# A change to a kernel

A Trainium2 kernel in raw Bass. Each change is traced through the code before it is run; then its result is given, and at the end why.

## The inputs

From the reference program:

~~~python
D_MODEL = 1024
BATCH = 1
SEQ = 512
DEPTH = 2
N_MEM = 256
RMS_EPS = 1e-6
N_SUBNORMS = 6
ML_HEADS = 4
ML_QK_DIM = D_MODEL // 2 // ML_HEADS
ML_V_DIM = D_MODEL // ML_HEADS
ML_CHUNK = 64
ML_GATE_CAP = 15.0
ML_IN_WIDTH = 2 * ML_HEADS * ML_QK_DIM + 2 * D_MODEL + 2 * ML_HEADS
SB_HEADS = 16
SB_HEAD_DIM = D_MODEL // SB_HEADS
SB_BLOCK = 128
XA_HEADS = 4
XA_HEAD_DIM = D_MODEL // XA_HEADS
D_FF = -(-8 * D_MODEL // (3 * 256)) * 256
N_ML_LAYERS = (DEPTH + 1) // 2
N_SB_LAYERS = DEPTH // 2
DEPTH_2 = 1
N_META = 16
HGRN_HEAD_V = 128
HGRN_WIDTH = D_MODEL // 2
HGRN_HEADS = HGRN_WIDTH // HGRN_HEAD_V
HGRN_EXPAND = 128
HGRN_KDIM = HGRN_HEADS * HGRN_EXPAND
CHUNK = 64
POOL_WINDOWS = (2, 4, 8, 16)
POOL_GROUPS = len(POOL_WINDOWS)
POOL_WIDTH = D_MODEL // 2
POOL_GROUP_DIM = POOL_WIDTH // POOL_GROUPS
D_FF_2 = 2816
CONV_WIDTH = 3
EPS = 1e-6
LOG_FLOOR = 1e-30
SPLITS = (HGRN_KDIM, HGRN_KDIM, HGRN_WIDTH, HGRN_WIDTH, POOL_WIDTH, D_MODEL, D_MODEL)
def setup_inputs(seed=0):
    out = dict(first_inputs(seed))
    for name, value in second_inputs(seed + 1).items():
        if name != "x":
            out[name + "_2"] = value
    return out
def setup_inputs(seed=0):
    import zlib
    import numpy as np
    out = dict(_drawn_inputs(seed))
    spreads = {}
    factors = {'ml_head_gain': 2.762,
     'meta_tokens_2': 2.862,
     'mix_norm_post_2': 3.044,
     'hgrn_out_norm_2': 5.481,
     'pool_scale_2': 4.024,
     'ffn_norm_post_2': 3.34,
     'ffn_conv_b_2': 8.0}
    for name, (base, spread) in spreads.items():
        noise = np.random.default_rng([zlib.crc32(name.encode()), seed]).standard_normal(out[name].shape)
        drawn = base * np.exp(spread * noise) if base else spread * noise
        out[name] = __import__('jax').numpy.asarray(drawn.astype(out[name].dtype))
    for name, factor in factors.items():
        out[name] = (out[name] * factor).astype(out[name].dtype)
    return out
~~~

## The kernel

This version passes the check below. Parts that the changes do not touch are left out, as marked.

~~~python
from contextlib import ExitStack
import numpy as np
import concourse.bass as bass
from concourse import mybir
from concourse.alu_op_type import AluOpType as ALU
F32 = mybir.dt.float32
F32R = mybir.dt.float32r
I32 = mybir.dt.int32
ACT = mybir.ActivationFunctionType
AX = mybir.AxisListType
P = 128
D = 1024
DT = D // P
S = 512
META = 16
N = S + META
# ... lines 17 to 23 left out
SB_H, SB_D = 16, 64
# ... lines 25 to 30 left out
LAND = 6
# ... lines 32 to 41 left out
UNIT = {}
_at = 0
for _n, _w in (("ml_q", 4), ("ml_k", 4), ("ml_og", 8), ("ml_v", 8), ("ml_out", 8),
               ("xa_k0", 8), ("xa_v0", 8), ("xa_q0", 8), ("xa_o0", 8), ("up0", 2 * FT), ("down0", 8 * DOWN_UNITS),
               ("sb_q", 8), ("sb_k", 8), ("sb_v", 8), ("sb_out", 8),
               ("xa_k1", 8), ("xa_v1", 8), ("xa_q1", 8), ("xa_o1", 8), ("up1", 2 * FT), ("down1", 8 * DOWN_UNITS),
               ("mix_in", 20), ("mix_gates", 16), ("mix_branch", 8), ("mix_out", 8), ("up2", 2 * FT), ("down2", 8 * DOWN_UNITS)):
    UNIT[_n] = _at
    _at += _w
UNITS = _at
class Signal:
    def __init__(self, sem):
        self.sem, self.n = sem, 0
    def up(self, by=1):
        self.n += by
        return self.sem, by
    def now(self):
        return self.sem, self.n
    def at(self, n):
        return self.sem, n
class Map:
    def __init__(self, nc):
        self.nc = nc
        self.at = -(-nc.sbuf_base // 64) * 64
    def place(self, name, shape, dt=F32, over=None):
        size = 4 * int(np.prod(shape[1:]))
        at = self.at if over is None else over
        if over is None:
# ... lines 70 to 81 left out
def shape_constants():
    c = np.zeros((P, CONST_ALL), np.float32)
    s, t = np.arange(P)[:, None], np.arange(P)[None, :]
    put = lambda name, v: c.__setitem__((slice(None), slice(*CONST[name])), v)
# ... lines 86 to 104 left out
XS = slice(META, N)
# ... lines 106 to 122 left out
X_HALVES = {p + 1: [({5: 0, 6: G0}.get(p, META), CUT), (CUT, N)] for p in LAST}
def counts(by_halves, whole, halved):
    at, before = 0, []
# ... lines 126 to 137 left out
def build(nc, units, xT, memT, vecs_d, gates_w, gates_b, pool_w, conv_d, consts_d, masks_d, out):
    assert units.shape[0] == UNITS
    ctx = ExitStack()
    with ctx:
        pe, act, dve, pool, sp = nc.tensor, nc.scalar, nc.vector, nc.gpsimd, nc.sync
        m = Map(nc)
        sb = m.place
        sem = lambda name: Signal(ctx.enter_context(nc.semaphore(name)))
        x = sb("x", [P, DT, N])
        y_wide = m.at
        u_hi = sb("u_hi", [P, DT, N], F32R)
        u_lo = sb("u_lo", [P, DT, N], F32R)
        y_ffn = sb("y_ffn", [P, DT, N], F32, over=y_wide)[:, :, META:]
        land_at = m.at
        w_land = sb("w_land", [P, LAND, UT * P])
        w_lo = sb("w_lo", [P, LAND, UT * P], F32R, over=land_at)
# ... lines 154 to 185 left out
        def halves(name, at, *shape):
            assert at + int(np.prod(shape)) <= ARENA
            v = sb(name, [P, *shape], F32R, over=arena_at + 4 * at)
            return v[(slice(None),) * (1 + len(shape))]
# ... lines 190 to 199 left out
        const = lambda name: consts[:, slice(*CONST[name])]
# ... lines 201 to 214 left out
        gw_hi, gw_lo = (halves(f"gw{n}", 21504 + n * DT * 36, DT, 36) for n in range(2))
        rows = tmp
        ig, lf = rows[0:4, 0, 0:S], rows[0:4, 1, 0:S]
        w1, w2 = rows[0:4, 2, 0:S], rows[0:4, 3, 0:S]
        floor_rows = rows[32:36, 3, 0:S]
        ml_w = area(4096, 2, SPAN)
        ml_h = area(22528, 4, S)
        den = [acc[:, 0:S], rstd_y[:, 0:S]]
        y_mix = area(0, 8, S)
        mem_in = area(4096, DT, MEM)
        m_hi, m_lo = halves("m_hi", 6144, DT, MEM), halves("m_lo", 8192, DT, MEM)
        rstd_m, m_sum, m_sq = tmp[:, 3, 0:MEM], tmp[:, 2, 0:MEM], tmp[:, 0:2, 0:MEM]
        xa_k_hi, xa_v_hi, xa_q_hi = (halves(*a_) for a_ in (("xa_k_hi", 10240, DT, MEM), ("xa_v_hi", 12288, 2, D), ("xa_q_hi", 14336, 8, S)))
        xa_k_lo, xa_v_lo, xa_q_lo = (halves(*a_) for a_ in (("xa_k_lo", 18432, DT, MEM), ("xa_v_lo", 20480, 2, D), ("xa_q_lo", 6144, 8, S)))
        xa_kT, xa_v, xa_qT = area(18432, DT, MEM), area(20480, 2, D), area(6144, 8, S)
        Pn, pT_hi, pT_lo = area(4096, 8, MEM), halves("xa_pT_hi", 0, 4, S), halves("xa_pT_lo", 2048, 4, S)
        mx, sm = tmp[:, 0, 0:8], tmp[:, 1, 0:8]
        sb_qT, sb_kT = area(0, 8, S), area(4096, 8, S)
        sb_v = area(12288, 4, D)
        sp_ = area(16384, 2, SPAN)
        aT_of = lambda h, i: area((18944, 10752)[i % 2] if h == 0 else 20224, SPAN)
        sp_hi, sp_lo = halves("sp_hi", 8192, 2, SPAN), halves("sp_lo", 16384, 2, SPAN)
# ... lines 237 to 244 stand in the diff
        scores = lambda h, part: flat[:, 3 * 512 * h + SB_PS_PART[part][0]:3 * 512 * h + SB_PS_PART[part][1]]
        block = lambda h, b, skip=0: flat[:, 3 * 512 * h + SB_PS[b] + skip:3 * 512 * h + SB_PS[b] + S - b * P]
        HN = HG_H * N
        b_hi, b_lo = halves("b_hi", 2 * HN, DT, N), halves("b_lo", 4 * HN, DT, N)
        proj = area(0, 20, N)
        f, vp, q_hg, iT, g_hg = (proj[:, 4 * n:4 * n + 4, :] for n in range(5))
        mix_dst = lambda o: (f, q_hg, iT, vp, g_hg)[o // 4][:, o % 4, :] if o < 20 else gate_ahead(o - 20)
        flat_hn = lambda n: area(n * HN, HN)
        kT_hg, aT_hg, low_f = area(5 * HN, 4, N), area(6 * HN, 4, N), area(6 * HN, HN)
        work = 7 * HN
        masks = area(work, len(LEVELS), P).bitcast(I32)
        late = ARENA - N - 4 * META - 4 * P
        reset, inv = area(late, N), area(late + N, 4, META)
        pool_w_sb = area(late + N + 4 * META, 4, P)
        bufs, _a = {}, work + 896
        for name, size in (("e0", 1024), ("e1", 1024), ("a0", 1024), ("a1", 1024), ("sc", 1024), ("state", 512),
                           ("i_tok", 512), ("k_tok", 512)):
            bufs[name] = area(_a, size)
            _a += size
        o_hg = sq[:, :, :].rearrange("p a n -> p (a n)")[:, 0:1024]
        ee, ac = [bufs["e0"], bufs["e1"]], [bufs["a0"], bufs["a1"]]
        sc, state, i_tok, k_tok = (bufs[n] for n in ("sc", "state", "i_tok", "k_tok"))
        lb, lb1, gam = small[:, 0, :], small[:, 1, :], small[:, 2, :]
        decay_all = small[:, 2:4, :].rearrange("p a b -> p (a b)")
        low = vecs[:, len(VEC) * DT + 4 * HALF_VEC["lower"]:len(VEC) * DT + 4 * HALF_VEC["lower"] + 4]
        sg = area(7 * HN, 16, N)
        gate_ahead = lambda o: (area(_a, N), area(_a + N, N), acc, rstd_y)[o]
        assert _a + 2 * N <= late
        y_mix2 = area(2 * DT * N, DT, N)
        landed = [sem(f"unit_landed{j}") for j in range(LAND)]
        unit_hi, unit_lo, unit_done = sem("unit_hi"), sem("unit_lo"), sem("unit_multiplied")
        x_loaded = [sem(f"x_loaded{n}") for n in range(DT // 2)]
        vecs_loaded, consts_loaded, gates_loaded, mem_loaded, mix_loaded, stored = (
            sem(n) for n in ("vecs_loaded", "consts_loaded", "gates_loaded", "mem_loaded", "mix_loaded", "out_stored"))
        full = [sem(f"bank{b}_full") for b in range(8)]
        emptied = [sem(f"bank{b}_emptied") for b in range(8)]
        act_own, dve_own, pool_own = sem("act_own"), sem("dve_own"), sem("pool_own")
        eps_set = sem("eps_set")
        x_new, u_hi_at, u_lo_at, x_sq, x_sum, rstd_at = (sem(n) for n in ("x_new", "u_hi", "u_lo", "x_squared", "x_summed", "rstd"))
        y_sum, rstd_y_at, y_sq = sem("y_summed"), sem("rstd_y"), sem("y_squared")
        mem_hi_at, mem_lo_at, mem_sq_at, mem_sum_at, rstd_m_at = (sem(n) for n in ("mem_hi", "mem_lo", "mem_squared", "mem_summed", "rstd_mem"))
        o_hi_at, o_lo_at = sem("mixed_hi"), sem("mixed_lo")
        ml_gate_v, ml_gate_s, ml_gw_hi, ml_gw_lo = (sem(n) for n in ("ml_gate_dve", "ml_gate_act", "ml_gw_hi", "ml_gw_lo"))
        ml_og_at, ml_arg, ml_exp, ml_s, ml_sq, ml_r, ml_scaled = (
            sem(n) for n in ("ml_og", "ml_args", "ml_decays", "ml_weights", "ml_num_squared", "ml_h_rstd", "ml_h_scaled"))
# ... lines 290 to 297 stand in the diff
            sem(n) for n in ("hg_qk", "hg_i", "hg_args", "hg_exp_k", "hg_exp_q", "hg_keys", "hg_queries", "hg_scores", "hg_i_tok",
                             "hg_k_tok", "hg_state", "hg_ends", "hg_o", "hg_o_squared", "hg_rstd", "hg_normed"))
        sg_at, z_at, b_hi_at, b_lo_at, gate_scaled = (sem(n) for n in ("sg", "z", "branch_hi", "branch_lo", "gate_scaled"))
        holder = {}
        ready_at, emptied_at, emptied_by, banks_at = {}, {}, {}, {}
        def holds(name, banks, ready):
            s = emptied[banks[0]]
            s.n += 1
            ready_at[name], emptied_at[name], emptied_by[name], banks_at[name] = ready, (s.sem, s.n), (s.sem, 1), banks
            for b in banks:
                holder[b] = emptied_at[name]
        def u_rhs(k, c0, c1):
            return u_hi[:, k, c0:c1], u_lo[:, k, c0:c1]
        def xo_rhs(k, c0, c1):
            return xa_q_hi[:, k, c0 - META:c1 - META], xa_q_lo[:, k, c0 - META:c1 - META]
        def m_rhs(k, c0, c1):
            return m_hi[:, k, c0:c1], m_lo[:, k, c0:c1]
        def hid_rhs(k, c0, c1):
            return hid_hi[:, k, c0:c1], hid_lo[:, k, c0:c1]
        def hid_cols(k, c0, c1):
            return hid_rhs(k, c0 - META, c1 - META)
        def b_rhs(k, c0, c1):
            return b_hi[:, k, c0:c1], b_lo[:, k, c0:c1]
        def u_tok(k, b):
            cols = slice(META + b * P, META + (b + 1) * P)
            return u_hi[:, k, cols], u_lo[:, k, cols]
# ... lines 324 to 331 left out
        def tensor_engine():
# ... lines 333 to 341 left out
            def tile(u, q, k, rhs, parts, banks, first, last, at=0):
                await_weights(u, q // (UT // 2))
                hi = w_hi[:, u % RING, q * P:(q + 1) * P]
                lo = w_lo[:, u % LAND, q * P:(q + 1) * P]
# ... lines 346 to 350 left out
            def output(name, o, outs, rhs, parts, banks, arrive=None):
                await_empty(banks)
                tiles = outs[o]
                for n, (uj, q, k) in enumerate(tiles):
                    if arrive and n in arrive:
                        pe.wait_ge(*arrive[n])
                    ins = tile(UNIT[name] + uj, q, k, rhs, parts, banks, n == 0, n == len(tiles) - 1)
                    if not any(t[0] == uj for t in tiles[n + 1:]) and not any(t[0] == uj for ts in outs[o + 1:o + 2] for t in ts):
                        ins.then_inc(*unit_done.up())
                holds((name, o), banks, unit_done.at(UNIT[name] + tiles[-1][0] + 1))
            def outputs(name, outs, rhs, parts, banks_of, first=0, last=None):
                for o in range(first, len(outs) if last is None else last):
# ... lines 363 to 368 left out
            def last_outputs(p, name, outs, rhs, banks_of, other_bank):
                first = DT - LAST[p]
                for h, (c0, c1) in enumerate(Y_HALVES[p]):
                    for o in range(first, DT):
# ... lines 373 to 375 left out
                        for n, (uj, q, k) in enumerate(tiles):
                            ins = tile(UNIT[name] + uj, q, k, rhs, [(c0, c1)], [bank], n == 0, n == len(tiles) - 1)
# ... lines 378 to 383 left out
                        holds((name, o, h), [bank], unit_done.at(UNIT[name] + tiles[-1][0] + 1) if h else full[bank].now())
# ... lines 385 to 387 left out
            def half_head(n, name, banks_of, abreast, part_of=None):
                parts, (early, all_) = part_of or (lambda o: PRE[n][1]), abreast
# ... lines 390 to 394 left out
                def half_tile(o, h, k):
# ... lines 396 to 398 left out
                    return tile(UNIT[name] + o, k, k, u_rhs, [part], [bank], k == 0, k == UT - 1, at)
                for h in range(2):
                    side_by_side = all_ if h else early
                    for k in range(UT):
                        pe.wait_ge(*u_lo_at.at(step(n, k, h)))
                        for o in range(side_by_side):
# ... lines 405 to 407 left out
                            if h and k == UT - 1:
                                ins.then_inc(*unit_done.up())
                                holds((name, o), banks_of(o), unit_done.at(UNIT[name] + o + 1))
                        if h == 0 and k == (3 if LAST[n - 1] == 2 else 4):
                            half_mean(n - 1, 1)
                    if h == 0:
                        for o in range(early, all_):
                            for k in range(UT):
                                half_tile(o, h, k)
            def norm_mean(n):
                pe.wait_ge(*x_sum.at(summed(n, 7)))
                mean(("x", n), acc, PRE[n][1], X_MEAN.get(n, 6))
            def head(n, name, banks_of, abreast, part_of=None):
# ... lines 421 to 423 left out
                for k in range(UT):
                    pe.wait_ge(*u_lo_at.at(step(n, k)))
                    if k < UT - 2:
                        for o in range(abreast):
                            tile(UNIT[name] + o, k, k, u_rhs, parts(o), banks_of(o), k == 0, False)
                for o in range(abreast):
                    for k in range(UT - 2, UT):
                        ins = tile(UNIT[name] + o, k, k, u_rhs, parts(o), banks_of(o), False, k == UT - 1)
                    ins.then_inc(*unit_done.up())
                    holds((name, o), banks_of(o), unit_done.at(UNIT[name] + o + 1))
            def by_token(name, u_, n_blocks, between=(), bank=None):
                between, bank = dict(between), bank or (lambda g, b: n_blocks * g + b)
                for g in range(2):
                    for b in range(n_blocks):
                        await_empty([bank(g, b)])
                    for j in range(4):
                        u = UNIT[name] + 4 * g + j
                        for kk in range(2):
                            await_weights(u, kk)
                            k, cols = 2 * j + kk, slice(kk * 4 * P, (kk + 1) * 4 * P)
                            for b in range(n_blocks):
                                u_h, u_l = u_(k, b)
                                for n, (a_, w_) in enumerate(((u_h, w_hi[:, u % RING]), (u_l, w_hi[:, u % RING]), (u_h, w_lo[:, u % LAND]))):
# ... lines 447 to 452 left out
                    for b in range(n_blocks):
                        holds((name, g, b), [bank(g, b)], unit_done.at(UNIT[name] + 4 * g + 4))
# ... lines 455 to 463 left out
            def mlstm():
# ... lines 465 to 472 left out
                for k in range(DT):
                    for n, (g_, u_) in enumerate(((gw_hi, u_hi), (gw_hi, u_lo), (gw_lo, u_hi))):
                        ins = pe.matmul(ps[0:36, 4, :], g_[:, k, :], u_[:, k, XS], start=k == 0 and n == 0, stop=k == DT - 1 and n == 2)
                ins.then_inc(*full[4].up())
                holds("ml_gates", [4], full[4].now())
                columns("ml", rstd[:, XS], 4, 5)
                outputs("ml_og", SQUARE, u_rhs, ONE, four)
                def broadcast(h):
# ... lines 481 to 487 left out
                    cols = slice(h * P, (h + 1) * P)
# ... lines 489 to 541 left out
                for k in range(UT):
                    pe.wait_ge(*o_lo_at.at(k + 1))
                    for o in range(3):
                        ins = tile(UNIT["ml_out"] + o, k, k, u_rhs, ONE, four(o), k == 0, k == UT - 1)
                        if k == UT - 1:
                            ins.then_inc(*unit_done.up())
                            holds(("ml_out", o), four(o), unit_done.at(UNIT["ml_out"] + o + 1))
# ... lines 549 to 552 left out
            def attend_memory(l):
                p = 3 * l
                if l:
                    busy(7, u_hi[:, 0, META:META + P], u_hi[:, 0, XS], 5)
                pe.wait_ge(*mem_sum_at.at(7 * l + 7))
                mean(("m", l), m_sum, MEM_PART, 6)
                if l:
                    busy(7, u_hi[:, 0, META:META + P], u_hi[:, 0, XS], 4)
# ... lines 561 to 572 left out
                def scores(h):
# ... lines 574 to 577 left out
                    for b in range(4):
                        at = 0
                        for n in range(2):
                            o, cols = 2 * h + n, slice(b * P, (b + 1) * P)
                            for q_, k_ in ((xa_q_hi, xa_k_hi), (xa_q_hi, xa_k_lo), (xa_q_lo, xa_k_hi)):
                                ins = pe.matmul(ps[:, B0 + b // 2, (b % 2) * MEM:(b % 2 + 1) * MEM], q_[:, o, cols], k_[:, o, :],
# ... lines 584 to 595 left out
                def times_v(h):
# ... lines 597 to 599 left out
                    for n in range(2):
                        await_empty([6 + n])
                        at, cols = 0, slice(h * XA_D + n * P, h * XA_D + (n + 1) * P)
# ... lines 603 to 611 left out
                def attended(o, k0, k1):
                    if k0 == 0:
                        await_empty(four(o))
                    for k in range(k0, k1):
                        if o == 0 or k == k0:
                            pe.wait_ge(*emptied_at["xa_o", l, k // 2, k % 2])
                        ins = tile(UNIT[f"xa_o{l}"] + o, k, k, xo_rhs, ONE, four(o), k == 0, k == UT - 1)
                    if k1 == UT:
                        ins.then_inc(*unit_done.up())
                        holds((f"xa_o{l}", o), four(o), unit_done.at(UNIT[f"xa_o{l}"] + o + 1))
# ... lines 622 to 650 left out
                    outputs(f"up{i}", PAIRS, u_rhs, ONE, wide, 4, 5)
                    norm_mean(n)
                    outputs(f"up{i}", PAIRS, u_rhs, ONE, wide, 5)
                else:
                    part_of = lambda o: ONE if o % 2 else GATE_PARTS
                    half_head(n, "up2", conv_banks, (3, 3), part_of)
                    for o in range(3, 2 * FT):
                        output("up2", o, PAIRS, u_rhs, part_of(o), conv_banks(o))
                        if o == 3:
                            norm_mean(n)
                pe.wait_ge(*hid_lo_at.at(FT * i + FT - 2))
                arrive = {FT - 2: hid_lo_at.at(FT * i + FT - 1), FT - 1: hid_lo_at.at(FT * i + FT)}
                for o in range(DT - LAST[p]):
                    output(f"down{i}", o, DOWN, hid_rhs, WIDE, four(o), arrive if o == 0 else None)
                last_outputs(p, f"down{i}", DOWN, hid_cols, four, {7: 7})
                if i == 2:
                    half_mean(p, 1)
            def stick_breaking():
                half_head(3, "sb_q", wide, (3, 4))
                outputs("sb_q", SQUARE, u_rhs, ONE, wide, 4, 5)
                norm_mean(3)
                outputs("sb_q", SQUARE, u_rhs, ONE, wide, 5)
# ... lines 673 to 682 stand in the diff
                        for b in blocks:
                            for at, (k_, q_) in enumerate(products):
                                pe.matmul(block(h, b), k_[R, b * P:(b + 1) * P], q_[R, b * P:S],
                                          start=b != 1 and at == 0, stop=False, skip_group_check=True)
                        for b in ((1, 2), (0,))[n]:
                            fill_ = sb_fill[:, 0:2 * P] if b == 1 else sb_fill[:, P:3 * P]
                            at = 3 * 512 * h + SB_PS[3 if b == 1 else b]
                            ins = pe.matmul(flat[:, at:at + 2 * P], ident_r, fill_, start=False, stop=False, skip_group_check=True)
                        ins.then_inc(*full[3 * h].up())
                        ready_at["sb_z", 2 * i + h, n] = full[3 * h].now()
                def sums(h, i):
                    at = 2 * i + h
                    pe.wait_ge(*sb_lo_at.at(2 * at + 1))
                    for b in (3, 2, 1, 0):
                        if b == 0 and at == 1:
                            pe.wait_ge(*sb_lo_at.at(2 * at + 2))
                        for j in range(3, b, -1):
                            for part in (sp_hi, sp_lo):
                                pe.matmul(block(h, b, (j - b) * P), neg_ones, part[:, h, SB_AT[j]:SB_AT[j] + S - j * P],
                                          start=False, stop=False, skip_group_check=True)
                        if b == 0:
                            pe.wait_ge(*sb_lo_at.at(2 * at + 2))
                        for part in (sp_hi, sp_lo):
                            ins = pe.matmul(block(h, b), neg_suffix, part[:, h, SB_AT[b]:SB_AT[b] + S - b * P],
                                            start=False, stop=part is sp_lo, skip_group_check=True)
# ... lines 708 to 710 left out
                def mixed(o, k0, k1):
                    await_empty(four(o))
                    for k in range(k0, k1):
                        pe.wait_ge(*o_lo_at.at(8 + k + 1))
                        ins = tile(UNIT["sb_out"] + o, k, k, u_rhs, ONE, four(o), k == 0, k == UT - 1)
                    if k1 == UT:
                        ins.then_inc(*unit_done.up())
                        holds(("sb_out", o), four(o), unit_done.at(UNIT["sb_out"] + o + 1))
                def times_v(i):
                    pe.wait_ge(*sb_a.at(2 * i + 2))
                    if i >= 2:
                        pe.wait_ge(*o_lo_at.at(8 + i - 1))
                    for b in range(4):
                        for h in range(2):
                            ins = pe.matmul(ps[64 * h:64 * h + 64, 6 + i % 2, b * P:S], sb_v[:, b, i * P + 64 * h:i * P + 64 * h + 64],
# ... lines 726 to 728 left out
                def first_scores():
                    await_empty([0, 1, 2])
                    pe.wait_ge(*sb_c.at(1))
                    z(0, 0)
                by_token("sb_v", u_tok, 4, [((3, 1), first_scores)], lambda g, b: 4 - g + b)
# ... lines 734 to 738 left out
                for i in range(SB_H // 2):
                    more = i + 1 < SB_H // 2
# ... lines 741 to 746 left out
                    if not more:
                        pe.wait_ge(*sb_a.at(2 * i + 1))
# ... lines 749 to 754 left out
                times_v(SB_H // 2 - 1)
# ... lines 756 to 758 left out
                outputs("sb_out", SQUARE, u_rhs, ONE, four, 3)
            filled = [0]
            def fill(count):
                for at in range(filled[0], min(filled[0] + count, FILLERS * 6 * UT)):
                    o, half, k, n = at // (6 * UT), at // (3 * UT) % 2, at // 3 % UT, at % 3
                    u, bank, (c0, c1) = UNIT["mix_in"] + FIRST_FILLER + o, 6 + half, TWO[half]
# ... lines 765 to 768 left out
                    w, r = ((w_hi[:, u % RING], u_hi), (w_hi[:, u % RING], u_lo), (w_lo[:, u % LAND], u_hi))[n]
# ... lines 770 to 883 left out
        def scalar_engine():
            table = act.preload_act_table_set
            def hi_to(n):
                while unit_hi.n < min(n, UNITS):
                    u = unit_hi.n
                    act.wait_ge(*landed[u % LAND].at(16 * (u // LAND + 1)))
                    if u >= RING:
                        act.wait_ge(*unit_done.at(u - RING + 1))
                    act.activation(w_hi[:, u % RING, :], w_land[:, u % LAND, :], ACT.Copy).then_inc(*unit_hi.up())
            def rsqrt_mean(name, parts, width, dst, raised, last=None):
# ... lines 894 to 900 left out
                act.activation(dst[:, a:z] if last is None else last, dst[:, a:z], ACT.Exp, scale=-0.5).then_inc(*raised.up())
# ... lines 902 to 904 left out
            def upper_step(n, k, h=0):
# ... lines 906 to 911 left out
                act.activation(u_hi[:, k, a:z], x[:, k, a:z], ACT.Copy, scale=col(gain, k)).then_inc(*u_hi_at.up())
# ... lines 913 to 921 left out
            def out_and_norm(p, name, outs, y, y_parts, following, steps=None):
# ... lines 923 to 937 left out
                if following:
                    hi_to(UNIT[following] + LAST[p] + 2)
# ... lines 940 to 949 left out
                for k in range(DT):
                    upper_step(n, k)
                    if k == (2 if LAST[p] == 2 else 3):
                        copy(DT - 1, 1)
                        hi_to(UNIT[following] + 4)
# ... lines 955 to 959 left out
                for k in range(DT):
                    if k in HI_BEFORE_SQUARE[n]:
                        hi_to(UNIT[following] + 5 + HI_BEFORE_SQUARE[n].index(k))
# ... lines 963 to 972 left out
            def norm_end(n, name):
                rsqrt_mean(("x", n), PRE[n][1], D, rstd, rstd_at)
                hi_to(UNIT[name] + 8)
            def hi_after(name, outs, o):
                if o == len(outs) - 1 or outs[o + 1][0][0] != outs[o][-1][0]:
                    hi_to(UNIT[name] + outs[o][-1][0] + LEAD + 1)
# ... lines 979 to 993 left out
            def mlstm():
# ... lines 995 to 1007 left out
                act.dma_start(sel_all, consts_d[:, slice(*CONST["sel"])]).then_inc(*gates_loaded.up(16))
# ... lines 1009 to 1036 left out
                for j in range(8):
                    hi_to(UNIT["ml_v"] + j + LEAD + 1)
# ... lines 1039 to 1049 left out
                    if j == 6:
                        for h in range(ML_H):
                            act.wait_ge(*ready_at["ml_bc", h, 1])
                            act.activation(floor_bc[:, h, :], ps[:, banks_at["ml_bc", h, 1][0], :], ACT.Square, scale=EPS ** 0.5).then_inc(*emptied_by["ml_bc", h, 1])
                            if h:
                                hi_to(UNIT["ml_v"] + LEAD + 7 + (h == 3))
# ... lines 1056 to 1079 left out
                def uppers(h):
                    for n in range(2):
                        kk = 2 * h + n
                        act.wait_ge(*ml_scaled.at(kk + 1))
                        act.activation(u_hi[:, kk, XS], ml_h[:, 2 * (h % 2) + n, :], ACT.Copy).then_inc(*o_hi_at.up())
# ... lines 1085 to 1109 left out
            def attend_memory(l):
# ... lines 1111 to 1119 left out
                for j in range(8):
                    hi_to(UNIT[f"xa_v{l}"] + j + LEAD + 1)
# ... lines 1122 to 1129 left out
                    if j >= 4:
                        pair = slice(2 * (j - 4), 2 * (j - 4) + 2)
# ... lines 1132 to 1137 left out
                def values_hi(n):
                    b, c = n % 2, slice(n // 2 * S, (n // 2 + 1) * S)
# ... lines 1140 to 1178 left out
                hi_to(UNIT[f"xa_o{l}"] + RING)
# ... lines 1180 to 1183 left out
            def ffn(i):
# ... lines 1185 to 1203 left out
                out_and_norm(p, f"down{i}", DOWN, y_ffn, ONE, ("sb_q", "mix_in", None)[i], mix_loads if i == 1 else None)
            def stick_breaking():
                norm_end(3, "sb_q")
                for name in ("sb_q", "sb_k"):
# ... lines 1208 to 1214 left out
                ins.then_inc(*sb_c.up())
# ... lines 1216 to 1218 left out
                def absolute(h, i, n):
                    act.wait_ge(*ready_at["sb_z", 2 * i + h, n])
# ... lines 1221 to 1228 left out
                def log1p(h, i, n):
                    act.wait_ge(*own_at["exp", h, n])
                    act.activation(part(h, n), part(h, n), ACT.Ln, bias=1.0).then_inc(*sb_ab.up())
                def weights(h, i, n):
# ... lines 1233 to 1237 left out
                    act.activation(aT_of(h, i)[:, a:z_], scores(h, n), ACT.Exp).then_inc(*(sb_a0, sb_a)[n].up())
                def out_hi(i):
                    act.wait_ge(*ready_at["sb_av", i])
                    act.activation(u_hi[:, i, XS], ps[:, 6 + i % 2, :], ACT.Copy).then_inc(*o_hi_at.up())
                for j in range(8):
                    hi_to(UNIT["sb_v"] + j + LEAD + 1)
                    if j % 4 == 3:
                        if j == 3:
                            act.wait_ge(*emptied_at["sb", "columns"])
                        for b in (1, 3):
                            tokens("sb_v", b, j // 4, sb_v)
# ... lines 1249 to 1255 left out
                for i in range(SB_H // 2):
# ... lines 1257 to 1272 left out
                    if i + 1 < SB_H // 2:
# ... lines 1274 to 1283 left out
                out_hi(SB_H // 2 - 1)
                memory_load(1)
                y_out(3, "sb_out", SQUARE, y_mix, ONE, lambda o: memory_steps(1, o))
# ... lines 1287 to 1294 left out
            def hgrn(n_pass, nt, T, c0):
# ... lines 1296 to 1315 left out
                hi_to(UNIT["mix_in"] + (18, 20, 23)[n_pass])
# ... lines 1317 to 1329 left out
                if n_pass:
                    hi_to(UNIT["mix_in"] + (0, 21, 24)[n_pass])
# ... lines 1332 to 1350 left out
            def mix():
# ... lines 1352 to 1368 left out
                hi_to(UNIT["mix_in"] + 17)
# ... lines 1370 to 1377 left out
                hi_to(UNIT["mix_in"] + 25)
# ... lines 1379 to 1393 left out
                for o in range(16):
                    hi_after("mix_branch", BRANCH, o)
                    if o % 2:
                        act.wait_ge(*z_at.at(o // 2 + 1))
                        act.activation(u_hi[:, o // 2, G0:], sq[:, 1, G0:], ACT.Copy).then_inc(*o_hi_at.up())
# ... lines 1399 to 1408 left out
        def vector_engine():
            def own():
                dve.wait_ge(*dve_own.now())
            def low_step(n, k, h=0):
# ... lines 1413 to 1415 left out
                dve.scalar_tensor_tensor(u_lo[:, k, a:z], x[:, k, a:z], col(gain, k), u_hi[:, k, a:z].bitcast(F32),
                                         ALU.mult, ALU.subtract).then_inc(*u_lo_at.up())
            def add(p, y, k, h=0):
# ... lines 1419 to 1425 left out
                else:
                    addend = half_addend(p, c1 - c0) if HALF_BANK.get(p) == 4 else y_
# ... lines 1428 to 1430 left out
                elif (k or h) and HALF_BANK.get(p) == 4:
# ... lines 1432 to 1477 left out
            def scaled(name, o, dst, parts, scale=None):
                dve.wait_ge(*ready_at[name, o])
                for (c0, c1), b in zip(parts, banks_at[name, o]):
                    w0 = c0 - parts[0][0]
                    v, p_ = dst[:, w0:w0 + c1 - c0], ps[:, b, 0:c1 - c0]
                    if scale is None:
# ... lines 1484 to 1506 left out
            def mlstm():
# ... lines 1508 to 1524 left out
                for o in range(DT):
                    scaled("ml_og", o, ml_og[:, o, :], ONE)
                    if o == 0:
                        dve.wait_ge(*ready_at["ml_gates"])
                        dve.tensor_tensor(ig, ps[0:4, 4, :], rstd[0:4, XS], ALU.mult).then_inc(*dve_own.up())
                        dve.tensor_tensor(rows[32:36, 1, 0:S], ps[32:36, 4, :], rstd[32:36, XS], ALU.mult).then_inc(*emptied_by["ml_gates"])
# ... lines 1531 to 1610 left out
                def lowers(h):
                    for n in range(2):
                        kk = 2 * h + n
                        dve.wait_ge(*o_hi_at.at(kk + 1))
                        dve.tensor_tensor(u_lo[:, kk, XS], ml_h[:, 2 * (h % 2) + n, :], u_hi[:, kk, XS].bitcast(F32), ALU.subtract).then_inc(*o_lo_at.up())
# ... lines 1616 to 1632 left out
            def memory_steps(l, o):
# ... lines 1634 to 1636 left out
                for k_ in [k - 1] * (k > 0) + [k] + [k + 1] * (k == DT - 2):
                    dve.wait_ge(*mem_hi_at.at(8 * l + k_ + 1))
                    dve.scalar_tensor_tensor(m_lo[:, k_, :], mem_in[:, k_, :], col("mem", k_), m_hi[:, k_, :].bitcast(F32),
                                             ALU.mult, ALU.subtract).then_inc(*mem_lo_at.up())
            def attend_memory(l):
                n, p = 3 * l + 1, 3 * l
                scale = XA_D ** -0.5
                def x_step(k):
# ... lines 1645 to 1649 left out
                    if k:
# ... lines 1651 to 1653 left out
                        dve.tensor_tensor(acc[:, XS], acc[:, XS], ps[:, SQ_BANK[n] + k % 2, 0:S], ALU.add).then_inc(*x_sum.up())
# ... lines 1655 to 1662 left out
                for j in range(8):
# ... lines 1664 to 1667 left out
                    if j == 3:
                        for pair in range(4):
                            o2 = slice(2 * pair, 2 * pair + 2)
# ... lines 1671 to 1678 left out
                def values_low(n):
                    b, c = n % 2, slice(n // 2 * S, (n // 2 + 1) * S)
# ... lines 1681 to 1735 left out
            def ffn(i):
                n, p = (2, 5, 7)[i], (2, 5, 7)[i]
                dve.wait_ge(*rstd_at.at(n + 1))
                rs, name = rstd[:, XS], f"up{i}"
# ... lines 1740 to 1755 left out
                        lag = lambda j: gt[:, META - G0 - j:META - G0 - j + S]
                        c = sq[:, f_ % 2, 0:S]
                        dve.tensor_scalar(c, lag(0), tap(2), tap(3), ALU.mult, ALU.add).then_inc(*dve_own.up())
                        own()
                        dve.scalar_tensor_tensor(c, lag(1), tap(1), c, ALU.mult, ALU.add).then_inc(*dve_own.up())
                        own()
                        dve.scalar_tensor_tensor(c, lag(2), tap(0), c, ALU.mult, ALU.add).then_inc(*conv_at.up())
                    else:
                        dve.tensor_tensor(w, bank, rs, ALU.mult).then_inc(*emptied_by[name, o])
                        dve.wait_ge(*emptied_at[name, o])
                        dve.wait_ge(*silu_at.at(FT * i + f_ + 1))
                        dve.tensor_tensor(w, w, g_ if i < 2 else sq[:, f_ % 2, 0:S], ALU.mult).then_inc(*hid_at.up())
                        dve.wait_ge(*hid_hi_at.at(FT * i + f_ + 1))
                        dve.tensor_tensor(hid_lo[:, f_, :], w, hid_hi[:, f_, :].bitcast(F32), ALU.subtract).then_inc(*hid_lo_at.up())
                out_and_norm(p, f"down{i}", y_ffn, META, S, i < 2)
            def stick_breaking():
                def split(v, hi, lo):
                    dve.tensor_copy(hi, v).then_inc(*dve_own.up())
                    own()
                    dve.tensor_tensor(lo, v, hi.bitcast(F32), ALU.subtract).then_inc(*sb_split.up())
                dve.wait_ge(*rstd_at.at(4))
                dve.wait_ge(*x_new.at(added(2, DT - 1, 1)))
# ... lines 1778 to 1791 stand in the diff
                        a, z_ = SB_PART[n]
                        return [t[:, h, a:z_] for t in (sp_, sp_hi, sp_lo)]
                    def value(n):
                        v = chunk(n)[0]
                        dve.wait_ge(*sb_ab.at(2 * (2 * i + h) + n + 1))
                        dve.scalar_tensor_tensor(v, scores(h, n), 0.0, v, ALU.max, ALU.add).then_inc(*dve_own.up())
                    def upper(n):
                        own()
                        dve.tensor_copy(chunk(n)[1], chunk(n)[0]).then_inc(*dve_own.up())
                    def lower(n):
                        v, hi, lo = chunk(n)
                        dve.tensor_tensor(lo, v, hi.bitcast(F32), ALU.subtract).then_inc(*sb_lo_at.up())
                    value(0)
                    upper(0)
                    if i or not h:
                        value(1)
                        own()
                        lower(0)
                    else:
                        own()
                        lower(0)
                        value(1)
                    upper(1)
                    own()
                    lower(1)
                def out_lo(i):
                    dve.wait_ge(*o_hi_at.at(16 + i + 1))
                    dve.tensor_tensor(u_lo[:, i, XS], ps[:, 6 + i % 2, :], u_hi[:, i, XS].bitcast(F32), ALU.subtract).then_inc(*o_lo_at.up())
                for b in (0, 2):
                    tokens("sb_v", b, 0, sb_v)
# ... lines 1822 to 1839 stand in the diff
                W, w = nt * T, HG_H * nt * T
                by_head = lambda v: v[:, 0:w].rearrange("p (h t) -> p h t", h=HG_H)
                by_tile = lambda v: v[:, 0:w].rearrange("p (h c t) -> p h c t", h=HG_H, t=T)
                tile4 = lambda v: v.rearrange("p h (c t) -> p h c t", t=T)
                q_, k_, b_ = (v[:, :, c0:c0 + W] for v in (q_hg, kT_hg, f))
                sc3 = sc[0:T, 0:w].rearrange("p (g t) -> p g t", t=T)
                in_banks = lambda bank: ps[0:T, bank:bank + nt, 0:HG_H * T].rearrange("p c (h t) -> p (c h) t", t=T) if nt > 1 else                     ps[0:T, bank, 0:HG_H * T].rearrange("p (h t) -> p h t", t=T)
                bc = lambda v: v.rearrange("p (o t) -> p o t", o=1).broadcast_to([T, HG_H * nt, T])
                levels = [B for B in LEVELS if B <= T]
                before, tiles_before = (0, 4, 11)[n_pass], (0, 1, 3)[n_pass]
                if n_pass == 0:
                    own()
                else:
                    dve.wait_ge(*hg_end.now())
                dve.tensor_tensor(by_head(ac[1]), q_, k_, ALU.mult).then_inc(*hg_qk.up())
                diagonal = ps[0:T, 4, 0:2 * HG_H * nt].rearrange("p (g o) -> p g o", o=2)[:, :, 0:1].broadcast_to([T, HG_H * nt, T])
                def masked(n):
                    dve.wait_ge(*ready_at["hg_products", n_pass, n])
                    dve.wait_ge(*hg_sc.now())
                    dve.copy_predicated(sc3, bc(masks[0:T, n, 0:T]), in_banks(2 * (n % 2))).then_inc(*hg_sc.up())
                def level_args(n):
                    B, e_ = levels[n], ee[n % 2]
# ... lines 1862 to 1892 left out
                dve.tensor_tensor(by_head(ac[0]), k_, by_head(ee[0]), ALU.mult).then_inc(*hg_ke.up())
                dve.wait_ge(*hg_eB.at(before + n_pass + len(levels) + 1))
                dve.tensor_tensor(by_head(ac[1]), q_, by_head(ee[1]), ALU.mult).then_inc(*hg_ke.up())
                for c in range(nt):
# ... lines 1897 to 1900 left out
                    for h in range(HG_H):
                        hs, dc = slice(h * P, (h + 1) * P), h * nt + c
# ... lines 1903 to 1908 left out
                for c in range(nt):
                    of_c = lambda v: v[:, c * HG_H * T:(c + 1) * HG_H * T].rearrange("p (h t) -> p h t", h=HG_H)
                    at_ = slice(c0 + c * T, c0 + (c + 1) * T)
                    dve.tensor_tensor(aT_hg[:, :, at_], of_c(flat_o), of_c(ee[1]), ALU.mult).then_inc(*hg_end.up())
            def mix():
# ... lines 1914 to 2018 left out
                for o in range(16):
# ... lines 2020 to 2030 left out
                    if br:
                        dve.tensor_tensor(zt[:, G0:], zt[:, G0:], sq[:, 0, G0:], ALU.add).then_inc(*z_at.up())
                        dve.wait_ge(*o_hi_at.at(32 + k + 1))
                        dve.tensor_tensor(u_lo[:, k, G0:], zt[:, G0:], u_hi[:, k, G0:].bitcast(F32), ALU.subtract).then_inc(*o_lo_at.up())
# ... lines 2035 to 2043 left out
        def gpsimd_engine():
            def lo_to(n):
                while unit_lo.n < 2 * min(n, UNITS):
                    u = unit_lo.n // 2
                    pool.wait_ge(*unit_hi.at(u + 1))
                    for half in (slice(0, UT * P // 2), slice(UT * P // 2, UT * P)):
                        pool.tensor_tensor(w_lo[:, u % LAND, half], w_land[:, u % LAND, half], w_hi[:, u % RING, half].bitcast(F32),
                                           ALU.subtract).then_inc(*unit_lo.up())
            def memory_sums(l, name):
                for o in range(3, 7):
                    lo_to(UNIT[name] + o + LEAD + 1)
# ... lines 2055 to 2076 left out
                                       blk(by_head(ee[n % 2]))[:, :, :, 0:hb], ALU.mult).then_inc(*hg_k.up())
            lo_to(4)
            lo_to(UNIT["ml_out"] + LEAD)
            memory_sums(0, "ml_out")
            memory_sums(1, "sb_out")
            lo_to(UNIT["mix_in"] + 17)
            hgrn(0, 1, META, 0)
            lo_to(UNIT["mix_in"] + 18)
            hgrn(1, 2, P, META)
            lo_to(UNIT["mix_in"] + 21)
            hgrn(2, 2, P, META + 2 * P)
            lo_to(UNITS)
        def sync_engine():
            def unit_in(u):
                if u >= LAND:
                    sp.wait_ge(*unit_done.at(u - LAND + 1))
                sp.dma_start(w_land[:, u % LAND, :], units[u, :, :]).then_inc(*landed[u % LAND].up(16))
            xk = xT.rearrange("(k p) n -> p k n", p=P)
            sp.dma_start(vecs[:, :], vecs_d).then_inc(*vecs_loaded.up(16))
            for n in range(DT // 2):
                if n < EARLY:
                    unit_in(n)
# ... lines 2099 to 2106 stand in the diff
                    sp.dma_start(out[k * P:(k + 1) * P, c0 - META:c1 - META], x[:, k, c0:c1]).then_inc(*stored.up(16))
            sp.wait_ge(*stored.at(2 * 16 * DT))
        tensor_engine()
        scalar_engine()
        vector_engine()
        gpsimd_engine()
        sync_engine()
def tiles_of(w, tiles):
    k, m = w.shape[0] // P, w.shape[1] // P
    t = np.asarray(w).reshape(k, P, m, P).transpose(0, 2, 1, 3)
    return [t[a, b] for a, b in tiles]
def pack(*tile_lists):
    flat = [t for ts in tile_lists for t in ts]
    blank = np.zeros((P, P), np.float32)
    flat = [blank if t is None else t for t in flat]
    a = np.stack(flat).reshape(-1, UT, P, P)
    return a.transpose(0, 2, 1, 3).reshape(-1, P, UT * P)
def by_output(w, cols=None):
    k, m = w.shape[0] // P, w.shape[1] // P
    return tiles_of(w, [(a, b) for b in (cols or range(m)) for a in range(k)])
def by_token(w):
    return tiles_of(w, [(a, 4 * g + b) for g in range(2) for a in range(DT) for b in range(4)])
# ... lines 2129 to 2138 left out
def kernel(**inputs):
# ... lines 2140 to 2169 left out
    conv = np.stack([col(a["ffn_conv_w_2"][0, j]) for j in range(CONV)] + [col(a["ffn_conv_b_2"][0])], axis=2)
# ... lines 2171 to 2181 left out
~~~

## The check

Each version is built for the chip and then run in the instruction-level simulator with its race detector on. The run must end, and the outputs must be finite and agree with the reference within bounds. A version can fail by a data race, a semaphore race, a deadlock, NaN or inf, wrong values, a read of memory that it has not written, or a refusal by the build. The simulator fills memory that was never written with NaN and refuses most reads of bytes that still belong to an earlier tile. The race detector takes semaphore waits and drains, with what follows from them, as order. Queue order serves between TensorE's matmuls and transposes, except in the row-tile case below; on another engine it does not order a compute instruction's write after an earlier compute instruction's read, whatever the distance. It also counts as data races, when nothing orders them, two engines on one PSUM bank and 32-partition quadrant, reads included; two matmuls from different row tiles of one tiling mode into one bank and quadrant; and two Pool instructions in which different Q7 cores both read or both write the same 16 partitions, the cores being counted from each operand's start partition. A wait on an engine's compute instruction covers its earlier compute instructions. Most reads of SBUF or PSUM bytes last written under another tensor's name are refused, padding included.

## Change 1, to the kernel above

~~~diff
--- before.py
+++ after.py
@@ -237,8 +237,13 @@
         sb_q_lo, sb_k_lo = halves("sb_q_lo", 0, 8, S), halves("sb_k_lo", 4096, 8, S)
         split_rows = sb("sb_split", [P, 3, N], F32R, over=split_at)
         split_hi = [split_rows[:, n, 0:S] for n in range(3)] + [halves(f"sb_split{n}", 21504 + n * S, S) for n in range(5)]
-        sb_q_hi = lambda i: split_hi[i] if i < 4 else u_hi[:, i, XS]
-        sb_k_hi = lambda i: split_hi[4 + i] if i < 4 else u_lo[:, i, XS]
+        q_tile, k_tile = (lambda i: sb_q_lo[:, i, :]), (lambda i: sb_k_lo[:, i, :])
+        u_tiles = lambda k: [u_hi[:, k, XS], u_lo[:, k, XS]]
+        UNSTACKED = 2
+        STACKED = {0: split_hi[0:4], 1: split_hi[4:8], 3: u_tiles(6) + u_tiles(7), 4: split_hi[0:4], 5: split_hi[4:8],
+                   6: [q_tile(0), k_tile(0), q_tile(1), k_tile(1)], 7: [q_tile(2), k_tile(2), q_tile(3), k_tile(3)]}
+        SPLITS_BEFORE = {0: 4, 1: 4, 3: 6, 2: 8, 4: 10, 5: 12, 6: 14, 7: 16}
+        STACKS_BEFORE = {0: 18, 1: 18, 3: 27, 4: 36, 5: 45, 6: 54, 7: 63}
         sb_fill = halves("sb_fill", 24064, 3 * P)
         sums_c = sb("sums_c", [P, 4 * P], F32R, over=acc_at)
         neg_ones, neg_suffix, ident_r = (sums_c[:, n * P:(n + 1) * P] for n in range(3))
@@ -290,8 +295,8 @@
         xa_max, xa_p, xa_pT_at = (sem(n) for n in ("xa_max", "xa_weights", "xa_wT_hi"))
         xa_q_hi_at, xa_q_lo_at, xa_kv_hi_at, xa_kv_lo_at = (sem(n) for n in ("xa_q_hi", "xa_q_lo", "xa_kv_hi", "xa_kv_lo"))
         hid_at, silu_at, hid_hi_at, hid_lo_at, conv_at = (sem(n) for n in ("hid", "gate_act", "hid_hi", "hid_lo", "gate_conv"))
-        sb_split, sb_c, sb_ab, sb_lo_at, sb_a0, sb_a = (
-            sem(n) for n in ("sb_split", "sb_consts", "sb_log1p", "sb_lo", "sb_weights0", "sb_weights"))
+        sb_split, sb_stacked, sb_c, sb_ab, sb_lo_at, sb_a0, sb_a = (
+            sem(n) for n in ("sb_split", "sb_stacked", "sb_consts", "sb_log1p", "sb_lo", "sb_weights0", "sb_weights"))
         mix_gam, mix_exp, mix_sig, mix_clip, mix_log, mix_pool, mix_g, mix_scaled, mix_gated = (
             sem(n) for n in ("mix_bound", "mix_exp", "mix_sigmoid", "mix_clipped", "mix_logs", "mix_pooled", "mix_g", "mix_scaled", "mix_gated"))
         hg_qk, hg_i, hg_arg, hg_eA, hg_eB, hg_k, hg_q, hg_sc, hg_it, hg_kt, hg_st, hg_ke, hg_o, hg_osq, hg_r, hg_end = (
@@ -673,10 +678,17 @@
                 outputs("sb_k", SQUARE, u_rhs, ONE, lambda o: wide(o + 2))
                 columns("sb", rstd[:, XS], 4, 0)
                 def z(h, i):
-                    R = slice(64 * h, 64 * h + 64)
-                    products = ((sb_k_hi(i), sb_q_hi(i)), (sb_k_hi(i), sb_q_lo[:, i, :]), (sb_k_lo[:, i, :], sb_q_hi(i)))
-                    if h == 0:
-                        pe.wait_ge(*sb_split.at(4 + i + 1 if i < 4 else 2 * i + 2))
+                    if i == UNSTACKED:
+                        R, q_hi, k_hi = slice(64 * h, 64 * h + 64), u_hi[:, 4, XS], u_lo[:, 4, XS]
+                        products = ((k_hi, q_hi), (k_hi, q_tile(i)), (k_tile(i), q_hi))
+                        if h == 0:
+                            pe.wait_ge(*sb_split.at(SPLITS_BEFORE[i]))
+                    else:
+                        qh0, k0, qh1, ql1 = STACKED[i]
+                        R, k_ = slice(0, P), (k0, k_tile(i))[h]
+                        products = ((k_, (qh0, qh1)[h]), (k_, (q_tile(i), ql1)[h]))
+                        if h == 0:
+                            pe.wait_ge(*sb_stacked.at(16 * STACKS_BEFORE[i]))
                     for n, blocks in enumerate(((3, 1, 2), (0,))):
                         if i:
                             pe.wait_ge(*(sb_a0, sb_a)[n].at(2 * (i - 1) + h + 1))
@@ -1778,14 +1790,14 @@
                 dve.wait_ge(*x_sum.at(summed(3, 7)))
                 for o in range(DT):
                     scaled("sb_q", o, sb_qT[:, o, :], ONE, SB_D ** -0.5)
-                    if o < 4:
+                    if o < 2:
                         dve.wait_ge(*emptied_at["sb_q", o])
-                        split(sb_qT[:, o, :], sb_q_hi(o), sb_q_lo[:, o, :])
+                        split(sb_qT[:, o, :], STACKED[o][0], q_tile(o))
                 for o in range(DT):
                     scaled("sb_k", o, sb_kT[:, o, :], ONE)
-                    if o < 4:
+                    if o < 2:
                         dve.wait_ge(*emptied_at["sb_k", o])
-                        split(sb_kT[:, o, :], sb_k_hi(o), sb_k_lo[:, o, :])
+                        split(sb_kT[:, o, :], STACKED[o][1], STACKED[o][3])
                 rstd_columns("sb", 4)
                 def softplus(h, i):
                     def chunk(n):
@@ -1822,18 +1834,29 @@
                 softplus(0, 0)
                 for b in (0, 2):
                     tokens("sb_v", b, 1, sb_v)
+                def split_pair(i):
+                    free = {4: 0, 5: 1, 6: 1, 7: 3}.get(i)
+                    if free is not None:
+                        dve.wait_ge(*ready_at["sb_z", 2 * free + 1, 1])
+                    if i == UNSTACKED:
+                        split(sb_qT[:, i, :], u_hi[:, 4, XS], q_tile(i))
+                        split(sb_kT[:, i, :], u_lo[:, 4, XS], k_tile(i))
+                    else:
+                        split(sb_qT[:, i, :], STACKED[i][0], q_tile(i))
+                        split(sb_kT[:, i, :], STACKED[i][1], STACKED[i][3])
+                dve.wait_ge(*emptied_at["sb_q", DT - 1])
+                dve.wait_ge(*emptied_at["sb_k", DT - 1])
+                for b in range(4):
+                    dve.wait_ge(*ready_at["sb_v", 1, b])
+                split_pair(3)
                 for i in range(SB_H // 2):
                     softplus(1, i)
                     if i + 1 < SB_H // 2:
                         softplus(0, i + 1)
                     if i:
                         out_lo(i - 1)
-                    if i < 4:
-                        if i == 0:
-                            dve.wait_ge(*emptied_at["sb_q", DT - 1])
-                            dve.wait_ge(*emptied_at["sb_k", DT - 1])
-                        split(sb_qT[:, 4 + i, :], sb_q_hi(4 + i), sb_q_lo[:, 4 + i, :])
-                        split(sb_kT[:, 4 + i, :], sb_k_hi(4 + i), sb_k_lo[:, 4 + i, :])
+                    if i < 5:
+                        split_pair((2, 4, 5, 6, 7)[i])
                 out_lo(SB_H // 2 - 1)
                 y_out(3, "sb_out", y_mix, META, S, lambda o: memory_steps(1, o))
             def hgrn(n_pass, nt, T, c0, first):
@@ -2099,8 +2122,31 @@
                 sp.dma_start(x[:, 2 * n:2 * n + 2, :], xk[:, 2 * n:2 * n + 2, :]).then_inc(*x_loaded[n].up(16))
             sp.dma_start(consts[:, :], consts_d[:, 0:CONST_W]).then_inc(*consts_loaded.up(16))
             sp.dma_start(conv[:, :, :], conv_d.rearrange("p (k n) -> p k n", k=FT)).then_inc(*consts_loaded.up(16))
+            def stack(i, stage):
+                qh0, k0, qh1, ql1 = STACKED[i]
+                a, b = slice(0, 64), slice(64, P)
+                moves = (((qh1[a], qh0[b]), (qh1[b], qh0[b]), (k_tile(i)[a], k0[b]), (k_tile(i)[b], ql1[b])),
+                         ((qh0[b], qh0[a]), (k0[b], ql1[a])),
+                         ((ql1[a], q_tile(i)[b]), (ql1[b], q_tile(i)[b])),
+                         ((q_tile(i)[b], q_tile(i)[a]),))[stage]
+                for to, from_ in moves:
+                    sp.dma_start(to.bitcast(F32), from_.bitcast(F32)).then_inc(*sb_stacked.up(16))
             for u in range(EARLY, UNITS):
                 unit_in(u)
+                early = u - UNIT["sb_v"] - 2
+                if 0 <= early < 4:
+                    if early == 0:
+                        sp.wait_ge(*sb_split.at(SPLITS_BEFORE[1]))
+                    else:
+                        sp.wait_ge(*sb_stacked.now())
+                    stack(0, early)
+                    stack(1, early)
+                if u == UNIT["sb_out"] + LAND - 1:
+                    for i in range(3, SB_H // 2):
+                        sp.wait_ge(*sb_split.at(SPLITS_BEFORE[i]))
+                        for stage in range(4):
+                            sp.wait_ge(*sb_stacked.now())
+                            stack(i, stage)
             for h, (c0, c1) in enumerate(Y_HALVES[7]):
                 for k in range(DT):
                     sp.wait_ge(*x_new.at(added(7, k, h)))
~~~

### Trace

**Step 1. Hunks in order.**
- Hunk 1 drops `sb_q_hi`/`sb_k_hi`. It adds `q_tile`, `k_tile`, `STACKED`, `UNSTACKED = 2` and two threshold tables, over the existing `split_hi`, `sb_q_lo`, `sb_k_lo`, `u_hi` and `u_lo`.
- Hunk 2 adds semaphore `sb_stacked`.
- Hunk 3 makes `z(h, i)` two K=128 products from stacked operands. Pair 2 keeps three K=64 products.
- Hunk 4: DVE splits early only for pairs 0 and 1; the low part of k goes to `STACKED[o][3]`.
- Hunk 5 adds `split_pair`, called for 3 before the loop and for 2, 4, 5, 6, 7 inside it.
- Hunk 6: SP issues SBUF-to-SBUF copies in four stages per pair, nine DMAs each.

**Step 2. Do the copies build the right operands?** With a = rows 0:64 (head 0) and b = rows 64:128 (head 1), DVE leaves qh0 = q_hi, k0 = k_hi, ql1 = k_lo, q_tile = q_lo.
- Stage 0 gives qh1 = [q_hi1; q_hi1] and k_tile = [k_hi1; k_lo1].
- Stage 1 gives qh0 = [q_hi0; q_hi0] and k0 = [k_hi0; k_lo0].
- Stage 2 gives ql1 = [q_lo1; q_lo1].
- Stage 3 gives q_tile = [q_lo0; q_lo0].

For h=0, `(k0, qh0)` and `(k0, q_tile)` sum hi·hi + lo·hi + hi·lo + lo·lo. For h=1, `(k_tile, qh1)` and `(k_tile, ql1)` do the same. The old value is reproduced with one small extra term, so values hold.

**Step 3. Are the stages ordered among themselves?** Stage 1 overwrites qh0[b] and k0[b], which stage 0 reads. Stage 2 overwrites ql1, which stages 0 and 1 read. Stage 3 overwrites q_tile[b], which stage 2 reads. The Trainium skill's DMA page says two DMAs on one queue are not ordered and only the full semaphore count is. Each later stage is preceded by `sp.wait_ge(*sb_stacked.now())`, the full total. Within a stage no destination is another move's source.

**Step 4. Can a shared count be met by the wrong DMAs?** Early stages put 8, 4, 4 and 2 DMAs on the semaphore: 128, 192, 256, 288. PE waits 16·18 = 288 for pairs 0 and 1. `stack(3, 0)` is issued only after SP itself waits for 288, so later increments cannot fill in. Pair 3 ends at 432 = 16·27, and pair 4's first stage waits for that. Pairs 4 to 7 give 36, 45, 54 and 63. Every threshold is a full total.

**Step 5. Split counts.** DVE order is q0, q1, k0, k1 (4), pair 3 (6), pair 2 (8), then 4, 5, 6, 7 (10, 12, 14, 16). `SPLITS_BEFORE` agrees. `sb_split` rises on the second DVE instruction of each split, which also reads `v`, so the DMA overwriting k_tile(i), the same bytes as `sb_kT[:, i]`, follows that read.

**Step 6. Reuse of buffers.**
- Pair 4 takes `split_hi[0:4]` from pair 0; DVE waits `ready_at["sb_z", 1, 1]`, the last matmul of z(1,0). PE had waited 288, so the older copies are also covered.
- Pair 5 waits on z(1,1) for `split_hi[4:8]`.
- Pair 6 takes q_tile and k_tile of 0 and 1, and waits on z(1,1).
- Pair 7 takes tiles 2 and 3, and waits on z(1,3), which follows z(1,2) on PE.
- The DMA-written third entries follow through the `sb_split` wait.
- `free = 0` is handled by `is not None`.
- `ready_at` is filled because `tensor_engine()` is traced first.

**Step 7. u_hi and u_lo as storage.** Pair 3 uses columns 6 and 7, pair 2 column 4. PE reads all of these for `sb_v`; DVE waits `ready_at["sb_v", 1, b]`, which is `unit_done` for all eight sb_v units, before `split_pair(3)`. Later `out_hi(4)`, `out_hi(6)` and `out_hi(7)` wait for `sb_av` of those pairs, which comes after z of pairs 2 and 3 on PE; `out_lo` follows `o_hi_at`. No overlap remains.

**Step 8. Does anyone take 4096..6144 too early?** `mem_in` covers k_tile(0..3), now live until z(1,7). `memory_load(1)` comes on ACT after `out_hi(7)`, which waits for `sb_av` 7, itself after z(1,7). In `stick_breaking`, `y_mix` at 0 is written only from sb_out results. Both are later than the new readers. Who else writes the `split_at` bytes is in left-out lines.

**Step 9. Can SP block something it waits for?** At u = sb_v+2, `unit_in` waits `unit_done` sb_v−3, then SP waits for split 4, which needs sb_k outputs 0 and 1, long loaded. At sb_v+5 it waits `unit_done` = sb_v, meaning all sb_k units and no sb_v unit. So `first_scores` may stall inside sb_v without holding the copies back.

At sb_out+5, SP waits `unit_done` = sb_out (all sb_v), then sits through pairs 3 to 7. Unit sb_out+6 would in any case need sb_out unit 0 to be multiplied, after `mixed`, so no unit is newly withheld that ACT could have converted during the early trips.

**Step 10. Does the DVE/PE/SP ring advance?** DVE trip 0 does softplus(1,0) and (0,1), then pair 2. Trip 1 does (1,1) and (0,2), then pair 4. Trip 2 needs z(0,3), which needs stack 3 (split 6, before the loop). Trip 3 needs z(0,4), which needs stack 4 (split 10, trip 1). Trip 4 makes pair 7. Trip 6 needs z(0,7), which needs stack 7 from trip 4. Each need lies at least one trip back. PE's exact trip order is partly left out, but softplus order fixes z(0, i+1) before z(0, i+2).

**Step 11. Legality and names.** Both DMA sides are bitcast to F32, so no cast occurs on a hardware-generated queue, in keeping with the DMA page's rule that casts go to GpSimd. Partition shifts are ordinary for DMA. Bytes are read under the names they were written in: `sb_k_lo` through k_tile on both halves, `sb_q_lo` by DVE and DMA, `sb_split*`, `u_hi`, `u_lo`. Whether the builder objects to float32r matmul operands whose bytes a DMA wrote as F32 is not stated; the Trainium skill does not say. This stays as remaining risk.

**Step 12. PSUM.** z keeps its banks, its `start=b != 1 and at == 0`, and the same final fill matmul. Pair 2 keeps row tile 0 in banks 0 to 2 and 64 in banks 3 to 5; K=128 is another tiling mode and PE order serves. `if i:` still waits `sb_a0`/`sb_a` before overwriting.

**Step 13. Weighing.** No certain fault was found. The riskiest new access is SP's overwriting of half-tiles in place, closed by `sp.wait_ge(*sb_stacked.now())` before each stage and by PE's `16 * STACKS_BEFORE[i]`. The forecast is a pass, with a builder refusal over the F32 bitcast, or an unseen user of `split_at`, as the leftover doubt.

Verdict before the run: it passes the check (chance of passing: 77 in 100).

### Result

The version passed the check. It also gave the right result on a Trainium2 chip.

## Why change 1 passed

A near version failed with a semaphore race:

~~~text
SemaphoreRace: SP (I-22306) increments semaphore 179:sb_stacked from 432 to 448 and is not ordered after PE (I-5139)'s wait for it >= 432, which can be met by SP (I-22304) (incremented it to 432) and also by this update: on hardware the wait may pass after either.
~~~

From that version to this one:

~~~diff
--- before.py
+++ after.py
@@ -2146,6 +2146,5 @@
                         sp.wait_ge(*sb_split.at(SPLITS_BEFORE[i]))
                         for stage in range(4):
-                            if stage:
-                                sp.wait_ge(*sb_stacked.now())
+                            sp.wait_ge(*sb_stacked.now())
                             stack(i, stage)
             for h, (c0, c1) in enumerate(Y_HALVES[7]):
~~~

The weak place is one semaphore, `sb_stacked`, carrying every copy batch while PE waits at totals such as 432 (16·27, pair 3). Pairs 0 and 1 add 18 DMAs (288) and pair 3 adds 9 more (432).

In the near version `if stage:` skipped the SP wait at stage 0. After pair 3's last copy (SP I-22304, to 432), pair 4's first copy (SP I-22306, 432 to 448) was held back only by `sp.wait_ge(*sb_split.at(SPLITS_BEFORE[i]))`, which orders DVE's splits and not pair 3's landed copies. PE I-5139's wait for 432 could therefore be met by either update, as the message says.

Here `sp.wait_ge(*sb_stacked.now())` stands before every `stack(i, stage)` of pairs 3 to 7. At pair 4's stage 0 it waits for 432, so nothing of pair 4 is issued until all 27 DMAs have landed.

The deciding rule comes from the message. The Trainium skill's DMA page gives the chip side: two in-flight DMAs sharing a semaphore can fill each other's count, since each engine posts its own increment. PE could then read a half-stacked `q_tile(3)`. The near version is not shown run on a chip; this version gave the right result there.

The trace in hindsight. Step 4 decided it: "pair 4's first stage waits for that" is the very wait missing in the near version. Its totals recount: 8, 4, 4 and 2 DMAs make 128, 192, 256, 288, then 432.

A false phrase, step 13: `sp.wait_ge(*sb_stacked.now())` "before each stage". The first early stage (`early == 0`) waits only on `sb_split` at 4. This is harmless, because no copy has been issued by then.

Steps 6, 8 and 10 leaned on left-out lines, for other users of `split_at` and for PE's trip order. The pass settles step 11's doubt about float32r operands written through F32 bitcasts: the build accepted them. It also shows no race from an unseen user of those bytes.

To carry over. Where DMA batches share one semaphore and another engine waits at an intermediate total, check that the next batch is ordered after that wait or after the increments it counts, for instance by the issuer itself waiting for that total, at batch boundaries as well as between stages.
